# A change to a kernel

A Trainium2 kernel in raw Bass. Each change is traced through the code before it is run; then its result is given, and at the end why.

## The inputs

From the reference program:

~~~python
D_MODEL = 2048
BATCH = 1
SEQ = 256
DEPTH = 1
D_RNN = 2048
N_RNN_BLOCKS = 8
RNN_BLOCK = D_RNN // N_RNN_BLOCKS
CONV_WIDTH = 4
LRU_C = 8.0
N_Q_HEADS = 32
N_KV_HEADS = 4
HEAD_DIM = 64
Q_GROUP = N_Q_HEADS // N_KV_HEADS
WINDOW = 128
ATTN_BLOCK = 128
ROPE_THETA = 10000.0
D_FF = 4 * D_MODEL
RMS_EPS = 1e-6
NEG_INF = -1e30
IN_SPLITS = (D_RNN, D_RNN, N_Q_HEADS * HEAD_DIM, N_KV_HEADS * HEAD_DIM, N_KV_HEADS * HEAD_DIM, D_MODEL, D_MODEL)
IN_OFFSETS = tuple(int(o) for o in np.cumsum(IN_SPLITS)[:-1])
D_IN = int(sum(IN_SPLITS))
Q_CHUNK = 128
A_CONFIGS = ((128, 1), (512, 4), (2048, 16))
N_A_GROUPS = len(A_CONFIGS)
A_HEADS_PER_GROUP = 4
A_HEADS = N_A_GROUPS * A_HEADS_PER_GROUP
A_BLOCK = 128
B_HEADS = 8
MOBA_BLOCK = 256
MOBA_TOPK = 3
C_KV_HEADS = 3
C_GROUP = 4
C_HEADS = C_KV_HEADS * C_GROUP
CMP_STRIDE = 16
CMP_LEN = 2 * CMP_STRIDE
CMP_HIDDEN = 128
SLC_BLOCK = 64
SLC_TOPN = 16
WIN = 512
FORCE_SCORE = 1e9
N_HEADS = A_HEADS + B_HEADS + C_HEADS
def setup_inputs(seed=0):
    out = dict(first_inputs(seed))
    for name, value in second_inputs(seed + 1).items():
        if name != "x":
            out[name + "_2"] = value
    return out
def setup_inputs(seed=0):
    import zlib
    import numpy as np
    out = dict(_drawn_inputs(seed))
    spreads = {}
    factors = {'b_rg_a': 8.0,
     'b_rg_x': 8.0,
     'attn_sinks': 3.353,
     'norm_attn_2': 4.933,
     'conv_b_2': 6.184,
     'norm_mlp_2': 5.65}
    for name, (base, spread) in spreads.items():
        noise = np.random.default_rng([zlib.crc32(name.encode()), seed]).standard_normal(out[name].shape)
        drawn = base * np.exp(spread * noise) if base else spread * noise
        out[name] = __import__('jax').numpy.asarray(drawn.astype(out[name].dtype))
    for name, factor in factors.items():
        out[name] = (out[name] * factor).astype(out[name].dtype)
    return out
~~~

## The kernel

This version passes the check below. Parts that the changes do not touch are left out, as marked.

~~~python
from contextlib import ExitStack
import concourse.bass as bass
import numpy as np
from concourse import mybir
F32 = mybir.dt.float32
F32R = mybir.dt.float32r
I32 = mybir.dt.int32
ALU = mybir.AluOpType
ACT = mybir.ActivationFunctionType
AX = mybir.AxisListType
P = 128
S = 256
D = 2048
NC_D = D // P
EPS = 1e-6
HD = 64
QS = HD ** -0.5
NEG = -1e30
SUB = 16
HALF = SUB // 2
# ... lines 21 to 27 left out
SC = 384
JOB_C, JOB_A, JOB_B = 0, 12, 16
N_CMP = S // 16 - 1
CMP_LEN = 32
KV_C = 3
# ... lines 33 to 38 left out
U0, N_UNITS, T0 = {}, 0, {}
_t = 0
for _name, _n, _ in STREAM:
    U0[_name], T0[_name] = N_UNITS, _t
# ... lines 43 to 55 left out
        self.eng, self.sem, self.base, self.i, self.per, self.k = eng, sem, 0, 0, 0, 0
    def begin(self, i, per):
        self.i, self.per, self.k = i, per, 0
# ... lines 59 to 61 left out
    def flush(self):
        self.base, self.k = self.base + self.k, 0
    def mark(self, ins):
        self.k += 1
        ins.then_inc(self.sem, 1)
        return self.base + self.i * self.per + self.k
    def wait(self, value):
        self.eng.wait_ge(self.sem, value)
# ... lines 70 to 73 left out
def windows(t, part, n_part, col, dims):
    a = t[part:part + n_part, col:col + 1]
    return bass.AP(a.tensor, a.offset, [list(a.ap[0])] + [list(d) for d in dims])
def program(nc, dram):
    with ExitStack() as ctx:
        top = [(nc.sbuf_base + 31) // 32 * 32]
        def place(name, shape, dtype=F32, at=None):
            size = int(np.prod(shape[1:])) * 4
            off = top[0] if at is None else at
            if at is None:
                top[0] += (size + 31) // 32 * 32
            return nc.alloc_sbuf_tensor_at(name, shape, dtype, offset=off)
# ... lines 86 to 90 left out
        KB = 1024
        w_raw = place("w_raw", [P, 2, SUB * P])
        w2 = place("w2", [P, 4, 2, HALF * P], F32R)
        w_hi, w_lo = w2[:, :, 0, :], w2[:, :, 1, :]
        x = place("x", [P, NC_D, S])
        h2 = place("h2", [P, NC_D, 2, S], F32R)
        h_hi, h_lo = h2[:, :, 0, :], h2[:, :, 1, :]
        reg_d = region(64 * KB)
        reg_c = region(16 * KB)
# ... lines 100 to 108 left out
        gates = place("gates", [P, 2 * NC_D, S], at=reg_d + 32 * KB)
# ... lines 110 to 132 left out
        vv = place("vv", [P, 2, S], at=reg_e)
# ... lines 134 to 139 left out
        bias_a = place("bias_a", [P, 3, SC], at=reg_e + 9 * KB + 256)
# ... lines 141 to 155 stand in the diff
        bias_b = place("bias_b", [P, 3, SC], at=reg_k)
        par = place("par", [P, N_PARAM])
        const = place("const", [P, N_CONST])
        ones = place("ones", [P, P])
        tmp_all = place("tmp", [P, 6, 264])
        tmp = [tmp_all[:, j, :] for j in range(6)]
# ... lines 162 to 167 left out
        low = place("low", [P, 2, S], at=reg_k + 3 * KB)
        sinks = place("sinks", [P, 32])
# ... lines 170 to 175 stand in the diff
        pos_i = place("pos_i", [P, S], I32, at=reg_c)
        pos = place("pos", [P, S], at=reg_c + KB)
# ... lines 178 to 184 left out
        PS = ctx.enter_context(nc.psum_tensor("PS", [P, 8, 512], F32))
        def sem(name):
            return ctx.enter_context(nc.semaphore(name))
        def pcol(name, c, width=1):
            return par[:, bass.ds(PARAM_COLS[name] + c, width)]
        par_landed = sem("par_landed")
        small_landed = sem("small_landed")
        x_landed = [sem(f"x_landed{k}") for k in range(4)]
        late_landed = sem("late_landed")
        w_landed = [sem(f"w_landed{s}") for s in range(2)]
        hi_ready = sem("hi_ready")
        lo_ready = sem("lo_ready")
        half_done = sem("half_done")
        acc_free = sem("acc_free")
# ... lines 199 to 201 left out
        sq_ready = sem("sq_ready")
# ... lines 203 to 206 left out
        h_hi_ready = sem("h_hi_ready")
        h_ready = sem("h_ready")
        raw_hi = sem("raw_hi")
# ... lines 210 to 218 stand in the diff
        rows_mm = sem("rows_mm")
# ... lines 220 to 231 left out
        rg_evac = sem("rg_evac")
# ... lines 233 to 239 left out
        yr_ready = sem("yr_ready")
# ... lines 241 to 292 left out
        def units_done(u):
            return 4 + 2 * u + 2
        block = ctx.enter_context(nc.Block())
        @block.sync
        def _(sp):
# ... lines 298 to 363 left out
            for g in range(4):
                own = slice(4 * g, 4 * g + 4)
                sp.wait_ge(x_new, 32 + 4 * g + 4)
                sp.dma_start(dram["out"][:, own, :], qy[:, own, :]).then_inc(out_stored, 16)
            sp.wait_ge(out_stored, 64)
# ... lines 369 to 400 stand in the diff
            def add_squares(norm):
                n = NC_D * norm
                pool.wait_ge(sums_ready, norm)
                pool.wait_ge(sq_ready, n + 1)
                pool.tensor_copy(sq_sum[:], tmp[0][:, 0:S]).then_inc(ss_step, 1)
                def add(c, s):
                    pool.wait_ge(sq_ready, n + c + 1)
                    pool.wait_ge(ss_step, 2 + n + c)
                    pool.tensor_tensor(sq_sum[:], sq_sum[:], tmp[s][:, 0:S], ALU.add).then_inc(ss_step, 1)
# ... lines 410 to 502 left out
        def _(pe):
# ... lines 504 to 601 left out
            def pair_v(name, i, first, odd):
# ... lines 603 to 608 left out
                for s in range(2):
                    for hf in range(2):
                        pe.wait_ge(lo_ready, 4 + 2 * (U0[name] + 2 * i + s) + hf + 1)
                        for k in range(HALF // 2):
                            w0, w1 = (w[:, 2 * s + hf, k * S:(k + 1) * S] for w in (w_hi, w_lo))
                            c = HALF * s + HALF // 2 * hf + k
                            for th in range(2):
                                acc = PS[:, 5 * odd + th, 0:S]
# ... lines 617 to 619 left out
                                mm = pe.matmul(acc, a1, w0, start=False, stop=c == NC_D - 1)
                        mm.then_inc(half_done, 1)
            def sum_features(norm):
# ... lines 623 to 628 stand in the diff
                pe.matmul(PS[:, 7, 0:S], ones[:], sq_sum[:], start=True, stop=False)
# ... lines 630 to 633 left out
                pe.wait_ge(sq_ready, NC_D * (norm + 1))
                pe.matmul(PS[:, 7, 0:S], ones[:], tmp[1][:, 0:S], start=False, stop=True).then_inc(sums_ready, 1)
            def add_square(norm, c):
# ... lines 637 to 639 left out
                pe.wait_ge(sq_ready, NC_D * norm + c + 1)
                mm = pe.matmul(PS[:, 7, 0:S], ones[:], tmp[c % 2][:, 0:S], start=c == 0, stop=c == NC_D - 1)
                mm.then_inc(ss_step if c < NC_D - 1 else sums_ready, 1)
            def keep_busy(n, a, b):
                for _ in range(n):
                    pe.matmul(PS[:, 6, :], a, b, start=True, stop=True)
# ... lines 646 to 655 stand in the diff
                    s, hf = hx // 2, hx % 2
                    u = U0["RG"] + 2 * bh + s
                    pe.wait_ge(lo_ready, 4 + 2 * u + hf + 1)
# ... lines 659 to 665 stand in the diff
                                r0, r1 = (r[:, 8 * bh + 4 * hf + 2 * b + kk, :] for r in (d_hi, d_lo))
                                pe.matmul(acc, w0, r0, start=kk == 0, stop=False)
# ... lines 668 to 674 stand in the diff
                pe.wait_ge(rope_done, c + 1)
                pe.matmul(PS[:, 6 + s, 0:S], rot_t, tmp[s][:, 0:S], start=True, stop=True).then_inc(rot_ready, 1)
# ... lines 677 to 683 stand in the diff
            pair_v("V", 0, True, 1)
            def scores1(gp, tile):
# ... lines 686 to 690 left out
                for e in range(2):
                    lo, up = HD * e, HD * e + HD
                    mm = pe.matmul(PS[:, 2 + e, P:SC], q1s[lo:up, P:S], kt[lo:up, gp, :], start=True, stop=True)
                mm.then_inc(s1_ready, 1)
            def turn1(tile):
                pe.wait_ge(p1_ready, tile + 1)
                pe.wait_ge(pt1_ready, 2 + 2 * tile)
                for e in range(2):
                    for b in range(3):
                        mm = pe.transpose(PS[:, 4 + e, b * P:(b + 1) * P], sb1[:, e, b * P:(b + 1) * P], ident)
# ... lines 701 to 744 left out
            for var in range(4):
                mm = pe.matmul(PS[0:32, 2 + var, :], table[:], onehot[:, var, :], start=True, stop=True)
                if var < 3:
# ... lines 748 to 754 stand in the diff
            keep_busy(16, u_hi[:, 0, 0:P], u2[:, 0].rearrange("p a b -> p (a b)"))
# ... lines 756 to 762 stand in the diff
            for j in range(CMP_LEN):
                for br in range(2):
                    lo, up = HD * br, HD * br + HD
                    mm = pe.matmul(PS[:, 2 + br, 0:KV_C * N_CMP], cw1[lo:up, j, :],
                                   kpe[lo:up].rearrange("p v n j -> p (v n) j")[:, :, j],
                                   start=j == 0, stop=j == CMP_LEN - 1)
            mm.then_inc(hid_mm, 1)
# ... lines 770 to 772 left out
            for kv in range(KV_C):
                mm = pe.matmul(PS[0:N_CMP, 7, kv * HD:(kv + 1) * HD], hid[:, 1, kv * N_CMP:(kv + 1) * N_CMP],
# ... lines 775 to 936 left out
            for h in range(NC_D // 2):
                pe.wait_ge(acc_free, T0["OB"] + max(2, 2 * h))
                pe.wait_ge(lo_ready, 4 + 2 * U0["OB"] + h + 1)
                for j in range(2):
                    acc = PS[:, 2 * (h % 2) + j, 0:S]
                    for k in range(SUB_B):
                        sub = SUB_B * j + k
                        w0, w1 = (w[:, h % 4, sub * P:(sub + 1) * P] for w in (w_hi, w_lo))
                        pe.matmul(acc, w0, h_hi[:, 6 + k, :], start=k == 0, stop=False)
                        pe.matmul(acc, w0, h_lo[:, 6 + k, :], start=False, stop=False)
                        mm = pe.matmul(acc, w1, h_hi[:, 6 + k, :], start=False, stop=k == SUB_B - 1)
                mm.then_inc(half_done, 1)
            for hx in range(2):
                product(f"FU{hx}", 44, f2, ready=None if hx else (h_ready, 4 + 3 * NC_D),
                        norm=None if hx else 5)
                product2(f"FD{hx}", 16, u2, (u_ready, 2 + 2 * FF1_H + FF2_H * hx), subs=DN2_SUB)
            sum_features(6)
# ... lines 954 to 959 left out
        def run_pairs(eng, name, trips, body, peel=False, link=None, per=0):
# ... lines 961 to 976 left out
        def _(act):
# ... lines 978 to 983 left out
            def half_hi(pair, s, hf, subs):
                n0, n1 = split_sizes(subs)
                n, off = (n0, 0) if hf == 0 else (n1, n0)
                if hf == 0:
                    act.wait_ge(w_landed[s], 16 * pair + 16)
                act.wait_ge(half_done, 4 * pair + 2 * s + hf + 1)
                act.activation(w_hi[:, 2 * s + hf, 0:n * P], w_raw[:, s, off * P:(off + n) * P], ACT.Copy)\
                    .then_inc(hi_ready, 1)
# ... lines 992 to 995 left out
            def next_hi(pair, s, subs, hf=None):
                at = (pair, 1) if s == 0 else (pair + 1, 0)
                for k in (0, 1) if hf is None else (hf,):
                    if subs:
                        half_hi(*at, k, subs)
# ... lines 1001 to 1030 left out
            def round_h(gain):
                with act.Fori(0, NC_D // 4) as i:
                    for s in range(4):
                        c = 4 * i + s
                        act.wait_ge(hv_ready, n_hv[0] + c + 1)
# ... lines 1036 to 1058 stand in the diff
                act.activation(d_hi[:, c, :], xr[:, c, :], ACT.Copy).then_inc(xr_hi, 1)
            def x_lower(c, s):
                act.wait_ge(half_done, units_done(U0["X"] + c))
                act.wait_ge(xr_ready, c + 1)
                act.activation(tmp[s][:, 3:3 + S], PS[:, s, S:2 * S], ACT.Copy).then_inc(x_low, 1)
            def tap(c, s):
# ... lines 1065 to 1112 stand in the diff
            act.preload_act_table(ACT.Exp)
            act.wait_ge(xr_lo, NC_D)
            def rope_in(c, s):
                act.wait_ge(half_done, units_done(U0["Q"] + c))
                act.wait_ge(rope_done, c + 1)
                act.activation(tmp[s][:, 0:S], PS[:, s, S:2 * S], ACT.Copy).then_inc(low_ready, 1)
            act.wait_ge(rg_evac, 2 + 8)
            with act.Fori(0, 8) as i:
                for s in range(2):
# ... lines 1122 to 1127 left out
                    act.activation(tmp[4 + s][:, 0:S], gates[:, c, :], ACT.Tanh).then_inc(lru_act, 1)
# ... lines 1129 to 1131 left out
            act.activation(gates[:, 0:NC_D, :], gates[:, 0:NC_D, :], ACT.Sqrt).then_inc(lru_mult, 1)
            rope_in(16, 0)
            next_hi(U0["Q"] // 2 + 8, 1, SUB)
# ... lines 1135 to 1142 stand in the diff
                act.activation(d_hi[:, c, :], tmp[4 + s][:, 0:S], ACT.Copy).then_inc(y_hi, 1)
            def body(i, n):
                for s in range(2):
                    c = 2 * i + s
                    first = isinstance(i, int)
# ... lines 1148 to 1167 stand in the diff
                act.wait_ge(o1_ready, 2 + tile)
                for e in range(2):
                    act.activation(pt1[:, e, :], PS[:, 4 + e, 0:SC], ACT.Copy).then_inc(pt1_ready, 1)
# ... lines 1171 to 1194 left out
            def body(i, n):
                for s in range(2):
# ... lines 1197 to 1202 stand in the diff
            def body(i, n):
                for s in range(2):
# ... lines 1205 to 1210 stand in the diff
            run_pairs(act, "MA", 8, body)
            act.preload_act_table(ACT.Sqrt)
# ... lines 1213 to 1251 left out
                def body(i, n):
                    for s in range(2):
                        c, name = 2 * i + s, f"DN{hx}"
                        pair = U0[name] // 2 + 2 * i + s
                        next_hi(pair, 0, n)
                        next_hi(pair, 1, n)
                        if hx:
                            act.wait_ge(acc_free, 2 + T0[name] + c + 1)
                            branch_square(c, s)
                            branch_gain("norm_mlp_post", c)
# ... lines 1262 to 1444 left out
                    def body(i, n):
                        for s in range(2):
                            pair = U0["FD0"] // 2 + 2 * i + s
                            next_hi(pair, 0, DN2_SUB)
                            next_hi(pair, 1, n if s else DN2_SUB)
# ... lines 1450 to 1452 left out
                    def body(i, n):
                        for s in range(2):
                            pair = U0["FD1"] // 2 + 2 * i + s
                            next_hi(pair, 0, DN2_SUB)
                            next_hi(pair, 1, n if s else DN2_SUB)
                            square_x("FD1", 2 * i + s, s)
                            act.activation(qy[:, 2 * i + s, :], x[:, 2 * i + s, :], ACT.Identity,
                                           scale=pcol("norm_final_2", 2 * i + s)).then_inc(out_scaled, 1)
# ... lines 1461 to 1464 left out
        def _(dve):
# ... lines 1466 to 1479 left out
            def half_lo(pair, s, hf, subs):
                n0, n1 = split_sizes(subs)
                n, off = (n0, 0) if hf == 0 else (n1, n0)
                slot = 2 * s + hf
                dve.wait_ge(hi_ready, 4 * pair + 2 * s + hf + 1)
                tt(w_lo[:, slot, 0:n * P], w_raw[:, s, off * P:(off + n) * P],
                   w_hi[:, slot, 0:n * P].bitcast(F32), ALU.subtract).then_inc(lo_ready, 1)
            def next_lo(pair, s, subs, hf=None):
                at = (pair, 1) if s == 0 else (pair + 1, 0)
                for k in (0, 1) if hf is None else (hf,):
                    if subs:
                        half_lo(*at, k, subs)
            def merge(out, s):
                return dve.tensor_reduce(out, PS[:, s, :].rearrange("p (a b) -> p b a", a=2), AX.X, ALU.add)
            n_norm, n_h, n_b = [0], [0], [0]
            rstd = tmp[3][:, 0:S]
# ... lines 1496 to 1503 stand in the diff
                bufs = [4, 0]
                def scaled(p, b):
                    dve.wait_ge(h_ready, n_h[0] + 2 * p + 2)
# ... lines 1507 to 1534 left out
            def add_branch(next_gain=None):
# ... lines 1536 to 1561 left out
                    add(NC_D // 2 - 1)
# ... lines 1563 to 1569 stand in the diff
                tt(w_lo[:, 2 * s + hf, :], w_raw[:, s, hf * HALF * P:(hf + 1) * HALF * P],
# ... lines 1571 to 1645 stand in the diff
            tap2 = link.mark(stt(last_t, tmp[1][:, 2:2 + S], conv_w(15, 2), last_t, ALU.mult, ALU.add))
            conv_lo(NC_D - 2)
            link.wait(tap2)
            link(stt(last_t, tmp[1][:, 1:1 + S], conv_w(15, 1), last_t, ALU.mult, ALU.add))
# ... lines 1650 to 1656 stand in the diff
            link(tt(lam[:, 4, :], lam[:, 2, :], lam[:, 3, :], ALU.mult))
# ... lines 1658 to 1661 left out
            link(stt(lam[:, 6, :], lam[:, 6, :], 1.0, lam[:, 4, :], ALU.add, ALU.mult))
# ... lines 1663 to 1669 stand in the diff
            c3 = float(np.float32(TWO_PI - c1 - c2))
# ... lines 1671 to 1675 left out
            for dst, turn in ((2, 0.0), (3, 0.25)):
# ... lines 1677 to 1680 left out
                link(stt(ang[:, dst, :], ang[:, 1, :], -c2, ang[:, dst, :], ALU.mult, ALU.add))
# ... lines 1682 to 1695 stand in the diff
            def gated_x(c):
                tt(gates[:, NC_D + c, :], gates[:, NC_D + c, :], xr[:, c, :], ALU.mult)
# ... lines 1698 to 1713 stand in the diff
                    next_lo(U0["Q"] // 2 + i, s, SUB)
# ... lines 1715 to 1718 left out
                    if more is False or not isinstance(i, int) or s:
                        dve.wait_ge(acc_free, 2 + T0["Q"] + c)
# ... lines 1721 to 1733 left out
            dve.wait_ge(acc_free, 2 + T0["Q"] + 16)
            rope(15, 1, qy[:, 15, :])
            join_q(16, 0)
# ... lines 1737 to 1743 stand in the diff
            def y_part(c, s):
                dve.wait_ge(y_hi, c + 1)
                tt(d_lo[:, c, :], tmp[4 + s][:, 0:S], d_hi[:, c, :].bitcast(F32), ALU.subtract).then_inc(y_lo, 1)
            def input(c):
                tt(gates[:, NC_D + c, :], gates[:, NC_D + c, :], gates[:, c, :], ALU.mult).then_inc(lru_in, 1)
            def recur(c, s):
# ... lines 1750 to 1758 stand in the diff
            def body(i, more):
                for s in range(2):
                    c, pair = 2 * i + s, U0["Y"] // 2 + i
                    first = more and isinstance(i, int)
                    next_lo(pair, s, SUB, 0)
                    recur(c, s)
# ... lines 1765 to 1772 stand in the diff
                        gate_y(c - 1, 1 - s)
            dve.wait_ge(lru_mult, 1)
            input(0)
            body(0, True)
# ... lines 1777 to 1784 stand in the diff
            next_lo(U0["V"] // 2, 1, SUB, 0)
# ... lines 1786 to 1813 left out
            for gp in range(2):
# ... lines 1815 to 1836 left out
                    body(i)
# ... lines 1838 to 1847 stand in the diff
                    dve.wait_ge(half_done, units_done(U0["MR"] + c))
                    dve.wait_ge(acc_free, T0["MR"] + c + 1)
                    link(merge(tmp[2 + s][:, 0:S], s))
                    tt(gates[:, c, :], tmp[2 + s][:, 0:S], tmp[s][:, 0:S], ALU.mult).then_inc(acc_free, 1)
            run_pairs(dve, "MR", 8, body, link=link, per=2)
            def mix_part(c, s):
                dve.wait_ge(mix_hi, c + 1)
                tt(d_lo[:, c, :], tmp[4 + s][:, 0:S], d_hi[:, c, :].bitcast(F32), ALU.subtract).then_inc(mix_lo, 1)
# ... lines 1856 to 1861 stand in the diff
                    if not isinstance(i, int) or i + s:
# ... lines 1863 to 1868 left out
                    tt(tmp[4 + s][:, 0:S], tmp[2][:, 0:S], gates[:, c, :], ALU.add).then_inc(mix_ready, 1)
            run_pairs(dve, "MA", 8, body, peel=True, link=link, per=2)
            mix_part(NC_D - 1, 1)
            def body(i, n):
                for s in range(2):
                    c = 2 * i + s
                    next_lo(U0["O"] // 2 + i, s, n)
                    dve.wait_ge(half_done, units_done(U0["O"] + c))
                    merge(qy[:, c, :], s).then_inc(acc_free, 1)
# ... lines 1878 to 1927 left out
                def body(i, n):
                    for s in range(2):
                        next_lo(U0[name] // 2 + i, s, n if s else subs_of[name])
# ... lines 1931 to 2110 left out
                def body(i, n):
                    for s in range(2):
                        c = 2 * i + s
                        pair = U0[name] // 2 + 2 * i + s
                        next_lo(pair, 0, subs_of[name])
                        next_lo(pair, 1, n if s else subs_of[name])
                        dve.wait_ge(half_done, units_done(2 * pair + 1))
                        link(tt(x[:, c, :], PS[:, s, S:2 * S], x[:, c, :], ALU.add))
                        tt(x[:, c, :], PS[:, s, 0:S], x[:, c, :], ALU.add).then_inc(acc_free, 1)
# ... lines 2120 to 2170 left out
        first = m % HD < HD // 2
# ... lines 2172 to 2223 left out
    for hx in range(2):
# ... lines 2225 to 2253 left out
    for hx in range(2):
# ... lines 2255 to 2272 left out
~~~

## The check

Each version is built for the chip and then run in the instruction-level simulator with its race detector on. The run must end, and the outputs must be finite and agree with the reference within bounds. A version can fail by a data race, a semaphore race, a deadlock, NaN or inf, wrong values, a read of memory that it has not written, or a refusal by the build. The simulator fills memory that was never written with NaN and refuses most reads of bytes that still belong to an earlier tile.

## Change 1, to the kernel above

~~~diff
--- before.py
+++ after.py
@@ -141,15 +141,14 @@
         sbc = place("sbc", [P, 2, 2, N_CMP], at=reg_e + 14 * KB)
         cmask = place("cmask", [P, 2, 2, N_CMP], at=reg_e + 14 * KB + 256)
         x_sq = place("x_sq", [P, NC_D, S], at=reg_d)
-        r2 = place("r2", [P, NC_D, 2, S], F32R, at=reg_d + 32 * KB)
-        r_hi, r_lo = r2[:, :, 0, :], r2[:, :, 1, :]
-        ht = place("ht", [P, 4, S], at=reg_c + 10 * KB)
         f2 = place("f2", [P, NC_D, 2, S], F32R, at=reg_c)
         f_hi, f_lo = f2[:, :, 0, :], f2[:, :, 1, :]
         reg_k = region(5 * KB)
         kt = place("kt", [P, 2, S], at=reg_k)
         sq_sum = place("sq_sum", [P, S], at=reg_k)
         rstd2 = place("rstd2", [P, S], at=reg_k + 2 * KB)
+        rstd_x = place("rstd_x", [P, S], at=reg_k + KB)
+        rstd_g = place("rstd_g", [P, S], at=reg_k + 3 * KB)
         cos = place("cos", [P, S], at=reg_k + 2 * KB)
         sin = place("sin", [P, S], at=reg_k + 3 * KB)
         is_reset = place("is_reset", [P, S], at=reg_k + 4 * KB)
@@ -170,6 +169,7 @@
         sp8 = place("sp8", [P, NC_D])
         eps = place("eps", [P, 1])
         small = place("small", [P, 64])
+        rstd_tok = place("rstd_tok", [P, 8])
         assert top[0] <= nc.sbuf_usable_end, (top[0], nc.sbuf_usable_end)
         ident = const[:, C_ID:C_ID + P]
         rot_t = const[:, C_ROT:C_ROT + P]
@@ -210,9 +210,12 @@
         raw_lo = sem("raw_lo")
         x_low = sem("x_low")
         x_scaled = sem("x_scaled")
-        rstd_ready = sem("rstd_ready")
-        ht_scaled = sem("ht_scaled")
-        ht_ready = sem("ht_ready")
+        y_low = sem("y_low")
+        y_scaled = sem("y_scaled")
+        gate_scaled = sem("gate_scaled")
+        tok_sums = sem("tok_sums")
+        tok_std = sem("tok_std")
+        tok_ready = sem("tok_ready")
         gain_scaled = sem("gain_scaled")
         branch_scaled = sem("branch_scaled")
         x_new = sem("x_new")
@@ -369,32 +372,10 @@
         @block.gpsimd
         def _(pool):
             pool.sem_inc(ss_step, 2)
-            for k in range(4):
-                own = slice(4 * k, 4 * k + 4)
-                pool.wait_ge(x_landed[k], 16)
-                pool.tensor_tensor(x_sq[:, own, :], x[:, own, :], x[:, own, :], ALU.mult).then_inc(sq_ready, 4)
+            pool.wait_ge(x_landed[3], 16)
             pool.dma_start(const[:], dram["const"]).then_inc(small_landed, 16)
             pool.dma_start(pos_i[:], dram["pos"].partition_broadcast(P)).then_inc(small_landed, 16)
             pool.dma_start(sinks[:], dram["sinks"].partition_broadcast(P)).then_inc(small_landed, 16)
-            def scaled_h(c):
-                pool.wait_ge(h_ready, c + 1)
-                pool.tensor_tensor(ht[:, c % 4, :], x[:, c, :], rstd2[:], ALU.mult).then_inc(ht_scaled, 1)
-            def gain_h(c):
-                pool.wait_ge(ht_scaled, c + 1)
-                pool.tensor_scalar(ht[:, c % 4, :], ht[:, c % 4, :], pcol("norm_mix_pre", c), None, ALU.mult)                    .then_inc(ht_ready, 1)
-            def lower_h(c):
-                pool.wait_ge(h_hi_ready, c + 1)
-                pool.tensor_tensor(h_lo[:, c, :], ht[:, c % 4, :], h_hi[:, c, :].bitcast(F32), ALU.subtract).then_inc(h_ready, 1)
-            pool.wait_ge(rstd_ready, 1)
-            scaled_h(0)
-            scaled_h(1)
-            gain_h(0)
-            for c in range(NC_D):
-                if c + 2 < NC_D:
-                    scaled_h(c + 2)
-                if c + 1 < NC_D:
-                    gain_h(c + 1)
-                lower_h(c)
             def free_last_square(norm):
                 pool.wait_ge(sums_ready, norm + 1)
                 pool.sem_inc(ss_step, 1)
@@ -623,6 +604,9 @@
                 if norm == 0:
                     pe.wait_ge(ss_step, 2 + NC_D)
                     pe.matmul(PS[:, 7, 0:S], ones[:], sq_sum[:], start=True, stop=True).then_inc(sums_ready, 1)
+                    for th in range(2):
+                        mm = pe.matmul(PS[:, 6, th:th + 1], sq_sum[:, th * P:(th + 1) * P], ones[:, 0:1], start=True, stop=True)
+                    mm.then_inc(tok_sums, 1)
                     return
                 pe.wait_ge(ss_step, 2 + NC_D * (norm + 1) - 1)
                 pe.wait_ge(std_ready, norm)
@@ -646,10 +630,9 @@
             def x_sums(i, s):
                 if isinstance(i, int) and s == 0:
                     sum_features(0)
-            pe.wait_ge(hi_ready, 1)
-            keep_busy(4, w_hi[:, 0, 0:P], w_hi[:, 0, 0:2 * S])
-            product("X", 16, r2, ready=(raw_lo, 0), mid=x_sums, joint=2)
-            pe.wait_ge(acc_free, 2 + T0["Q"])
+            pe.wait_ge(raw_lo, 1)
+            keep_busy(12, h_hi[:, 0, 0:P], h2[:, 0].rearrange("p a b -> p (a b)"))
+            product("X", 16, h2, ready=(raw_lo, 0), mid=x_sums, joint=2)
             with pe.Fori(0, 2) as bh:
                 pe.wait_ge(xr_lo, 8 * bh + 8)
                 for hx in range(4):
@@ -659,7 +642,7 @@
                     pe.wait_ge(rg_evac, 4 * bh + hx + 1)
                     for b in range(2):
                         for m in range(2):
-                            acc = PS[:, 2 * hf + b, m * S:(m + 1) * S]
+                            acc = PS[:, 2 + 2 * hf + b, m * S:(m + 1) * S]
                             for kk in range(2):
                                 sub = (b * 2 + m) * 2 + kk
                                 w0, w1 = (w[:, 2 * s + hf, sub * P:(sub + 1) * P] for w in (w_hi, w_lo))
@@ -668,7 +651,6 @@
                                 pe.matmul(acc, w0, r1, start=False, stop=False)
                                 mm = pe.matmul(acc, w1, r0, start=False, stop=kk == 1)
                     mm.then_inc(half_done, 1)
-            pe.wait_ge(rg_evac, 2 + 8)
             pe.wait_ge(small_landed, 48)
             def rotate(c, s):
                 pe.wait_ge(acc_free, 2 + T0["Q"] + c + 1)
@@ -677,7 +659,6 @@
             def rotate_mid(i, s):
                 if not (isinstance(i, int) and s == 0):
                     rotate(2 * i + s - 1, 1 - s)
-            pe.wait_ge(h_ready, 4 + NC_D)
             product("Q", 18, h2, mid=rotate_mid, peel=True)
             rotate(17, 1)
             product("Y", 16, h2)
@@ -748,7 +729,7 @@
                     keep_busy(3, d_hi[:, 0, 0:P], d2[:, 0].rearrange("p a b -> p (a b)"))
             mm.then_inc(rows_mm, 1)
             for hx in range(2):
-                product(f"UP{hx}", 32, h2, ready=None if hx else (h_ready, 4 + NC_D),
+                product(f"UP{hx}", 32, h2, ready=None if hx else (h_ready, 4),
                         norm=None if hx else 2, joint=3 if hx == 0 else 0)
                 product2(f"DN{hx}", 16, u2, (u_ready, 2 + FF1_H * hx))
             sum_features(3)
@@ -756,7 +737,7 @@
             for c in range(NC_D):
                 add_square(4, c)
             keep_busy(12, u_hi[:, 0, 0:P], u2[:, 0].rearrange("p a b -> p (a b)"))
-            product("C2", 12, h2, ready=(h_ready, 4 + 2 * NC_D), joint=3)
+            product("C2", 12, h2, ready=(h_ready, 4 + NC_D), joint=3)
             pair_v("VC", 0, True, 0)
             pe.wait_ge(consts2_landed, 64)
             pe.wait_ge(kpe_ready, KV_C)
@@ -1036,23 +1017,29 @@
                         act.activation(h_hi[:, c, :], tmp[(4, 5, 0, 1)[s]][:, 0:S], ACT.Identity, scale=pcol(gain, c))\
                             .then_inc(h_hi_ready, 1)
                 n_hv[0] += NC_D
-            def raw_high(c):
-                act.activation(r_hi[:, c, :], x[:, c, :], ACT.Identity, scale=pcol("norm_mix_pre", c)).then_inc(raw_hi, 1)
+            def raw_high(k):
+                act.wait_ge(x_landed[k], 16)
+                for c in range(4 * k, 4 * k + 4):
+                    act.activation(h_hi[:, c, :], x[:, c, :], ACT.Identity, scale=pcol("norm_mix_pre", c)).then_inc(raw_hi, 1)
+            def first_weights_hi(s, hf):
+                act.wait_ge(w_landed[s], 16)
+                act.activation(w_hi[:, 2 * s + hf, :], w_raw[:, s, hf * HALF * P:(hf + 1) * HALF * P], ACT.Copy)\
+                    .then_inc(hi_ready, 1)
+            def x_square(k):
+                own = slice(4 * k, 4 * k + 4)
+                act.activation(x_sq[:, own, :], x[:, own, :], ACT.Square).then_inc(sq_ready, 4)
             act.preload_act_table(ACT.Sqrt)
             act.wait_ge(par_landed, 16)
-            for k in range(2):
-                act.wait_ge(x_landed[k], 16)
-                for c in range(4 * k, 4 * k + 4):
-                    raw_high(c)
-            for hf in range(2):
-                for s in range(2):
-                    act.wait_ge(w_landed[s], 16)
-                    act.activation(w_hi[:, 2 * s + hf, :], w_raw[:, s, hf * HALF * P:(hf + 1) * HALF * P], ACT.Copy)\
-                        .then_inc(hi_ready, 1)
-            for k in range(2, 4):
-                act.wait_ge(x_landed[k], 16)
-                for c in range(4 * k, 4 * k + 4):
-                    raw_high(c)
+            raw_high(0)
+            raw_high(1)
+            first_weights_hi(0, 0)
+            x_square(0)
+            for s, hf in ((1, 0), (0, 1), (1, 1)):
+                first_weights_hi(s, hf)
+            raw_high(2)
+            raw_high(3)
+            for k in range(1, 4):
+                x_square(k)
             n_sq[0] += NC_D
             def conv_hi(c):
                 act.wait_ge(xr_ready, 2 + c + 1)
@@ -1065,48 +1052,45 @@
                 act.wait_ge(x_scaled, c + 1)
                 act.activation(tmp[2 + s][:, 0:S], tmp[s][:, 3:3 + S], ACT.Identity, scale=pcol("conv_w", 4 * c + 3),
                                bias=pcol("conv_b", c)).then_inc(tap_ready, 1)
-            def round_h_x(c, slot):
-                act.wait_ge(ht_ready, c + 1)
-                act.activation(h_hi[:, c, :], ht[:, slot, :], ACT.Copy).then_inc(h_hi_ready, 1)
-            def body(i, first=False, last=False):
+            def body(i):
                 for s in range(2):
                     c, pair = 2 * i + s, U0["X"] // 2 + i
-                    more = not last or s == 0
-                    if not first:
-                        x_lower(c, s)
-                        if more:
-                            half_hi(pair + 1, s, 0, SUB)
+                    x_lower(c, s)
+                    half_hi(pair + 1, s, 0, SUB)
                     tap(c, s)
-                    if more and (not first or s):
-                        half_hi(pair + 1, s, 1, SUB)
-                    if not first or s:
-                        conv_hi(c - 1)
-                    round_h_x(c, 2 * (i % 2) + s)
+                    half_hi(pair + 1, s, 1, SUB)
+                    conv_hi(c - 1)
             half_hi(1, 0, 0, SUB)
             x_lower(0, 0)
             half_hi(1, 0, 1, SUB)
             x_lower(1, 1)
             half_hi(1, 1, 0, SUB)
             deviation()
+            act.wait_ge(tok_sums, 1)
+            act.activation(rstd_tok[:, 0:2], PS[:, 6, 0:2], ACT.Sqrt, bias=eps[:, 0:1], scale=1.0 / D).then_inc(tok_std, 1)
             act.wait_ge(lam_exp_in, 1)
             act.activation(lam[:, 2, :], lam[:, 1, :], ACT.Exp).then_inc(lam_exp, 1)
-            body(0, first=True)
-            for i in range(1, 7):
+            tap(0, 0)
+            half_hi(1, 1, 1, SUB)
+            tap(1, 1)
+            conv_hi(0)
+            for i in range(1, 8):
                 body(i)
-            body(7, last=True)
+            act.preload_act_table(ACT.Sigmoid)
             conv_hi(NC_D - 1)
-            act.preload_act_table(ACT.Sigmoid)
-            with act.Fori(0, 2) as bh:
+            for bh in range(2):
                 for mat in range(2):
                     u, pair = U0["RG"] + 2 * bh + mat, U0["RG"] // 2 + bh
-                    next_hi(pair, mat, SUB)
                     for hf in range(2):
                         act.wait_ge(half_done, 4 + 2 * u + hf + 1)
                         for t in range(4):
                             c = 8 * bh + 4 * hf + t
-                            ins = act.activation(gates[:, 16 * mat + c, :], PS[:, 2 * hf + t // 2, t % 2 * S:(t % 2 + 1) * S],
+                            bank = 2 + 2 * hf + t // 2
+                            ins = act.activation(gates[:, 16 * mat + c, :], PS[:, bank, t % 2 * S:(t % 2 + 1) * S],
                                                  ACT.Sigmoid, bias=pcol("b_rg_x" if mat else "b_rg_a", c))
                         ins.then_inc(rg_evac, 1)
+                        if bh == 0 or mat == 0:
+                            half_hi(pair + 1, mat, hf, SUB)
             act.wait_ge(ang_ready, 1)
             act.activation(sin[:], ang[:, 2, :], ACT.Sin)
             act.activation(cos[:], ang[:, 3, :], ACT.Sin).then_inc(rope_tab, 1)
@@ -1135,8 +1119,12 @@
             act.preload_act_table(ACT.Gelu_apprx_tanh)
             rope_in(17, 1)
             act.wait_ge(rope_done, 2 + 18)
+            def y_lower(c, s):
+                act.wait_ge(half_done, units_done(U0["Y"] + c))
+                act.wait_ge(yr_ready, c + 1)
+                act.activation(tmp[s][:, 0:S], PS[:, s, S:2 * S], ACT.Copy).then_inc(y_low, 1)
             def gelu(c, s):
-                act.wait_ge(acc_free, 2 + T0["Y"] + c + 1)
+                act.wait_ge(y_scaled, c + 1)
                 act.activation(tmp[s][:, 0:S], tmp[s][:, 0:S], ACT.Gelu_apprx_tanh).then_inc(gelu_ready, 1)
             def round_y(c, s):
                 act.wait_ge(yr_ready, 2 + c + 1)
@@ -1148,20 +1136,25 @@
                     next_hi(U0["Y"] // 2 + i, s, n, 0)
                     if not first:
                         round_y(c - 2, s)
+                    if not first or s:
+                        y_lower(c - 1, 1 - s)
                     next_hi(U0["Y"] // 2 + i, s, n, 1)
                     if not first or s:
                         gelu(c - 1, 1 - s)
             run_pairs(act, "Y", 8, body, peel=True)
             next_hi(U0["V"] // 2, 0, SUB, 0)
             round_y(NC_D - 2, 0)
+            y_lower(NC_D - 1, 1)
             gelu(NC_D - 1, 1)
             next_hi(U0["V"] // 2, 0, SUB, 1)
             next_hi(U0["V"] // 2, 1, SUB, 0)
             round_y(NC_D - 1, 1)
             next_hi(U0["V"] // 2, 1, SUB, 1)
+            act.wait_ge(tok_ready, 1)
             act.wait_ge(half_done, units_done(U0["V"] + 1))
             for th in range(2):
-                act.activation(vv[:, th, :], PS[:, 5 + th, 0:S], ACT.Copy).then_inc(acc_free, 1)
+                act.activation(vv[:, th, :], PS[:, 5 + th, 0:S], ACT.Identity, scale=rstd_tok[:, 2 + th:3 + th])\
+                    .then_inc(acc_free, 1)
             act.preload_act_table(ACT.Exp)
             def copy_pt1(tile):
                 act.wait_ge(t1_ready, 2 + tile + 1)
@@ -1197,6 +1190,7 @@
                     c = 2 * i + s
                     next_hi(U0["MR"] // 2 + i, s, n)
                     act.wait_ge(acc_free, T0["MR"] + c + 1)
+                    act.wait_ge(gate_scaled, 2 * i + 2)
                     act.activation(tmp[s][:, 0:S], gates[:, c, :], ACT.Sigmoid).then_inc(sg_ready, 1)
                     act.activation(h_hi[:, c, :], qy[:, c, :], ACT.Copy).then_inc(ya_hi, 1)
             run_pairs(act, "MR", 8, body)
@@ -1205,6 +1199,7 @@
                     c = 2 * i + s
                     next_hi(U0["MA"] // 2 + i, s, n)
                     act.wait_ge(acc_free, T0["MA"] + c + 1)
+                    act.wait_ge(gate_scaled, NC_D + 2 * i + 2)
                     act.activation(tmp[s][:, 0:S], gates[:, NC_D + c, :], ACT.Sigmoid).then_inc(sg_ready, 1)
                     act.wait_ge(mix_ready, c + 1)
                     act.activation(d_hi[:, c, :], tmp[4 + s][:, 0:S], ACT.Copy).then_inc(mix_hi, 1)
@@ -1496,8 +1491,8 @@
             def inverse_deviation(out=rstd):
                 n_norm[0] += 1
                 dve.wait_ge(std_ready, n_norm[0])
-                dve.reciprocal(out, tmp[2][:, 0:S]).then_inc(rstd_ready, 1)
-                dve.wait_ge(rstd_ready, n_norm[0])
+                link(dve.reciprocal(out, tmp[2][:, 0:S]))
+                link.flush()
             rstd_twice = windows(tmp[3], 0, P, 0, [[0, 2], [1, S]])
             def normalise(gain, mid=None):
                 inverse_deviation()
@@ -1563,7 +1558,7 @@
                 n_b[0] += NC_D
             def raw_lower(c):
                 dve.wait_ge(raw_hi, c + 1)
-                stt(r_lo[:, c, :], x[:, c, :], pcol("norm_mix_pre", c), r_hi[:, c, :].bitcast(F32),
+                stt(h_lo[:, c, :], x[:, c, :], pcol("norm_mix_pre", c), h_hi[:, c, :].bitcast(F32),
                     ALU.mult, ALU.subtract).then_inc(raw_lo, 1)
             def first_weights(s, hf):
                 dve.wait_ge(hi_ready, 2 * hf + s + 1)
@@ -1571,75 +1566,66 @@
                    w_hi[:, 2 * s + hf, :].bitcast(F32), ALU.subtract).then_inc(lo_ready, 1)
             for c in range(8):
                 raw_lower(c)
-            first_weights(0, 0)
-            first_weights(1, 0)
+            for hf in range(2):
+                for s in range(2):
+                    first_weights(s, hf)
+            for c in range(8, NC_D):
+                raw_lower(c)
             dve.wait_ge(sq_ready, 8)
-            add_1 = link.mark(tt(x_sq[:, 0:4, :], x_sq[:, 0:4, :], x_sq[:, 4:8, :], ALU.add))
-            first_weights(0, 1)
-            first_weights(1, 1)
-            for c in range(8, 12):
-                raw_lower(c)
-            link.wait(add_1)
+            link(tt(x_sq[:, 0:4, :], x_sq[:, 0:4, :], x_sq[:, 4:8, :], ALU.add))
             dve.wait_ge(sq_ready, 12)
-            add_2 = link.mark(tt(x_sq[:, 0:4, :], x_sq[:, 0:4, :], x_sq[:, 8:12, :], ALU.add))
-            for c in range(12, NC_D):
-                raw_lower(c)
-            link.wait(add_2)
+            link(tt(x_sq[:, 0:4, :], x_sq[:, 0:4, :], x_sq[:, 8:12, :], ALU.add))
             dve.wait_ge(sq_ready, 16)
             link(tt(x_sq[:, 0:4, :], x_sq[:, 0:4, :], x_sq[:, 12:16, :], ALU.add))
             link(tt(x_sq[:, 0:2, :], x_sq[:, 0:2, :], x_sq[:, 2:4, :], ALU.add))
             tt(sq_sum[:], x_sq[:, 0, :], x_sq[:, 1, :], ALU.add).then_inc(ss_step, NC_D)
-            n_h[0] += NC_D
             def conv_lo(c):
                 dve.wait_ge(xr_hi, c + 1)
                 tt(d_lo[:, c, :], xr[:, c, :], d_hi[:, c, :].bitcast(F32), ALU.subtract).then_inc(xr_lo, 1)
-            def join_x_halves(c, s):
+            def join_halves(c, s):
                 dve.wait_ge(x_low, c + 1)
                 pad = tmp[s][:, 3:3 + S]
-                return tt(pad, PS[:, s, 0:S], pad, ALU.add)
+                tt(pad, PS[:, s, 0:S], pad, ALU.add).then_inc(acc_free, 1)
             def scale_x(c, s):
                 pad = tmp[s][:, 3:3 + S]
-                tt(pad, pad, rstd2[:], ALU.mult).then_inc(x_scaled, 1)
+                dve.wait_ge(acc_free, 2 + T0["X"] + c + 1)
+                tt(pad, pad, rstd_x[:], ALU.mult).then_inc(x_scaled, 1)
             def conv_w(c, k):
                 return pcol("conv_w", 4 * c + k)
-            def body(i, last=False):
+            def body(i):
                 for s in range(2):
                     c, pair = 2 * i + s, U0["X"] // 2 + i
                     pad, t2 = tmp[1 - s], tmp[3 - s][:, 0:S]
-                    more = not last or s == 0
-                    join_x_halves(c, s).then_inc(acc_free, 1)
+                    join_halves(c, s)
                     dve.wait_ge(tap_ready, c)
                     tap2 = link.mark(stt(t2, pad[:, 2:2 + S], conv_w(c - 1, 2), t2, ALU.mult, ALU.add))
-                    if more:
-                        half_lo(pair + 1, s, 0, SUB)
-                    dve.wait_ge(acc_free, 2 + T0["X"] + c + 1)
+                    half_lo(pair + 1, s, 0, SUB)
                     scale_x(c, s)
                     link.wait(tap2)
                     tap1 = link.mark(stt(t2, pad[:, 1:1 + S], conv_w(c - 1, 1), t2, ALU.mult, ALU.add))
                     conv_lo(c - 2)
-                    if more:
-                        half_lo(pair + 1, s, 1, SUB)
+                    half_lo(pair + 1, s, 1, SUB)
                     link.wait(tap1)
                     stt(xr[:, c - 1, :], pad[:, 0:S], conv_w(c - 1, 0), t2, ALU.mult, ALU.add).then_inc(xr_ready, 1)
-            join_x_halves(0, 0).then_inc(acc_free, 1)
+            join_halves(0, 0)
             half_lo(1, 0, 0, SUB)
-            join_x_halves(1, 1).then_inc(acc_free, 1)
+            join_halves(1, 1)
             half_lo(1, 0, 1, SUB)
             half_lo(1, 1, 0, SUB)
-            inverse_deviation(rstd2[:])
+            inverse_deviation(rstd_x[:])
             scale_x(0, 0)
             scale_x(1, 1)
             half_lo(1, 1, 1, SUB)
+            dve.wait_ge(tok_std, 1)
+            dve.reciprocal(rstd_tok[:, 2:4], rstd_tok[:, 0:2]).then_inc(tok_ready, 1)
             dve.wait_ge(tap_ready, 1)
             link(stt(tmp[2][:, 0:S], tmp[0][:, 2:2 + S], conv_w(0, 2), tmp[2][:, 0:S], ALU.mult, ALU.add))
             link(stt(tmp[2][:, 0:S], tmp[0][:, 1:1 + S], conv_w(0, 1), tmp[2][:, 0:S], ALU.mult, ALU.add))
             stt(xr[:, 0, :], tmp[0][:, 0:S], conv_w(0, 0), tmp[2][:, 0:S], ALU.mult, ALU.add).then_inc(xr_ready, 1)
             link.flush()
-            with dve.Fori(1, 7) as i:
+            with dve.Fori(1, 8) as i:
                 link.begin(i - 1, 4)
                 body(i)
-            link.begin(6, 4)
-            body(7, last=True)
             link.end(7)
             last_t = tmp[3][:, 0:S]
             dve.wait_ge(tap_ready, NC_D)
@@ -1650,7 +1636,6 @@
             stt(xr[:, 15, :], tmp[1][:, 0:S], conv_w(15, 0), last_t, ALU.mult, ALU.add).then_inc(xr_ready, 1)
             link.flush()
             conv_lo(NC_D - 1)
-            next_lo(U0["RG"] // 2, 0, SUB)
             dve.wait_ge(lam_exp, 1)
             link(ts(lam[:, 3, :], lam[:, 2, :], 2.0, None, ALU.add))
             link(dve.reciprocal(lam[:, 3, :], lam[:, 3, :]))
@@ -1663,7 +1648,7 @@
             link(ts(lam[:, 7, :], lam[:, 0, :], 0.0, 0.5, ALU.max, ALU.mult))
             link(tt(lam[:, 6, :], lam[:, 6, :], lam[:, 7, :], ALU.add))
             link(ts(sp8[:], lam[:, 6, :], 16.0, None, ALU.mult))
-            next_lo(U0["RG"] // 2, 1, SUB)
+            half_lo(U0["RG"] // 2 + 1, 0, 0, SUB)
             TWO_PI = 2 * np.pi
             c1 = 6.28125
             c2 = float(np.float32(np.round((TWO_PI - c1) * 2 ** 21) / 2 ** 21))
@@ -1682,14 +1667,18 @@
                 link(stt(ang[:, dst, :], ang[:, 1, :], -c3, ang[:, dst, :], ALU.mult, ALU.add))
                 if turn:
                     link(ts(ang[:, dst, :], ang[:, dst, :], np.pi / 2, None, ALU.add))
+                else:
+                    half_lo(U0["RG"] // 2 + 1, 0, 1, SUB)
                 ins = ts(ang[:, dst, :], ang[:, dst, :], edge, -edge, ALU.min, ALU.max)
                 if not turn:
                     link(ins)
             ins.then_inc(ang_ready, 1)
+            half_lo(U0["RG"] // 2 + 1, 1, 0, SUB)
             link(ts(is_reset[:], pos[:], 0.0, RESET, ALU.is_equal, ALU.mult))
             link.flush()
-            next_lo(U0["RG"] // 2 + 1, 0, SUB)
-            next_lo(U0["RG"] // 2 + 1, 1, SUB)
+            half_lo(U0["RG"] // 2 + 1, 1, 1, SUB)
+            half_lo(U0["Q"] // 2, 0, 0, SUB)
+            half_lo(U0["Q"] // 2, 0, 1, SUB)
             def log_decay(c):
                 r = gates[:, c, :]
                 stt(r, r, sp8[:, bass.ds(c, 1)], is_reset[:], ALU.mult, ALU.add).then_inc(lru_log, 1)
@@ -1698,16 +1687,21 @@
             def decay(c, s):
                 dve.wait_ge(lru_act, c + 1)
                 stt(gates[:, c, :], a_sq[:, c, :], 1.0, tmp[4 + s][:, 0:S], ALU.add, ALU.mult).then_inc(lru_pre, 1)
-            def rope(c, s, out):
+            def rope(c, s, out, last=False):
                 dve.wait_ge(rope_done, 2 + c)
                 link(tt(tmp[2][:, 0:S], tmp[s][:, 0:S], cos[:], ALU.mult))
                 dve.wait_ge(rot_ready, c + 1)
                 link(tt(tmp[3][:, 0:S], PS[:, 6 + s, 0:S], sin[:], ALU.mult))
+                if last:
+                    link(dve.tensor_copy(rstd_g[:], rstd_x[:]))
                 tt(out, tmp[2][:, 0:S], tmp[3][:, 0:S], ALU.add).then_inc(rope_done, 1)
             def join_q(c, s):
                 dve.wait_ge(low_ready, c + 1)
                 tt(tmp[s][:, 0:S], PS[:, s, 0:S], tmp[s][:, 0:S], ALU.add).then_inc(acc_free, 1)
             dve.wait_ge(rope_tab, 1)
+            tt(cos[:], cos[:], rstd_x[:], ALU.mult)
+            link(tt(sin[:], sin[:], rstd_x[:], ALU.mult))
+            link.flush()
             def body(i, more):
                 for s in range(2):
                     c = 2 * i + s
@@ -1737,7 +1731,7 @@
             next_lo(U0["Q"] // 2 + 8, 1, SUB)
             for t in range(2):
                 dve.wait_ge(acc_free, 2 + T0["Q"] + 17 + t)
-                rope(16 + t, t, kt[:, t, :])
+                rope(16 + t, t, kt[:, t, :], last=t == 1)
                 if t == 0:
                     join_q(17, 1)
             link.flush()
@@ -1750,9 +1744,12 @@
                 dve.wait_ge(yr_ready, c + 1)
                 dve.wait_ge(lru_in, c + 1)
                 dve.tensor_tensor_scan(tmp[2 + s][:, 0:S], a_lru[:, c, :], gates[:, NC_D + c, :], 0.0, ALU.mult, ALU.add)
-            def merge_y(c, s):
-                dve.wait_ge(half_done, units_done(U0["Y"] + c))
-                merge(tmp[s][:, 0:S], s).then_inc(acc_free, 1)
+            def join_y(c, s):
+                dve.wait_ge(y_low, c + 1)
+                tt(tmp[s][:, 0:S], PS[:, s, 0:S], tmp[s][:, 0:S], ALU.add).then_inc(acc_free, 1)
+            def scale_y(c, s):
+                dve.wait_ge(acc_free, 2 + T0["Y"] + c + 1)
+                tt(tmp[s][:, 0:S], tmp[s][:, 0:S], rstd_g[:], ALU.mult).then_inc(y_scaled, 1)
             def gate_y(c, s):
                 dve.wait_ge(gelu_ready, c + 1)
                 tt(tmp[4 + s][:, 0:S], tmp[2 + s][:, 0:S], tmp[s][:, 0:S], ALU.mult).then_inc(yr_ready, 1)
@@ -1765,8 +1762,10 @@
                     if more or s == 0:
                         input(c + 1)
                     if not first or s:
-                        merge_y(c - 1, 1 - s)
+                        join_y(c - 1, 1 - s)
                     next_lo(pair, s, SUB, 1)
+                    if not first or s:
+                        scale_y(c - 1, 1 - s)
                     if not first:
                         y_part(c - 2, s)
                     if not first or s:
@@ -1777,8 +1776,9 @@
             with dve.Fori(1, 7) as i:
                 body(i, True)
             body(7, False)
-            merge_y(NC_D - 1, 1)
+            join_y(NC_D - 1, 1)
             next_lo(U0["V"] // 2, 0, SUB, 0)
+            scale_y(NC_D - 1, 1)
             y_part(NC_D - 2, 0)
             gate_y(NC_D - 1, 1)
             next_lo(U0["V"] // 2, 0, SUB, 1)
@@ -1838,10 +1838,17 @@
                 link.end(8)
             out1(15)
             dve.memset(table[32:33, :], NEG).then_inc(table_ready, 1)
+            def scale_gates(p):
+                dve.wait_ge(acc_free, 2 + T0["MR"])
+                own = bass.ds(2 * p, 2)
+                tt(gates[:, own, :], gates[:, own, :], windows(rstd_g, 0, P, 0, [[0, 2], [1, S]]), ALU.mult)                    .then_inc(gate_scaled, 2)
+            scale_gates(0)
             def body(i, n):
                 for s in range(2):
                     c = 2 * i + s
                     next_lo(U0["MR"] // 2 + i, s, n)
+                    if s == 0:
+                        scale_gates(i + 1)
                     dve.wait_ge(ya_hi, c + 1)
                     tt(h_lo[:, c, :], qy[:, c, :], h_hi[:, c, :].bitcast(F32), ALU.subtract).then_inc(ya_lo, 1)
                     dve.wait_ge(sg_ready, c + 1)
@@ -1856,6 +1863,8 @@
             def body(i, n):
                 for s in range(2):
                     c = 2 * i + s
+                    if s == 0 and not isinstance(i, int):
+                        scale_gates(8 + i)
                     next_lo(U0["MA"] // 2 + i, s, n)
                     dve.wait_ge(sg_ready, NC_D + c + 1)
                     dve.wait_ge(half_done, units_done(U0["MA"] + c))
~~~

### Trace

1. The diff, in order.
- Placement: `r2`, `ht` go; `rstd_x` at `reg_k + KB`, `rstd_g` at `reg_k + 3 * KB`, `rstd_tok` [P, 8] arrive.
- Semaphores: `rstd_ready`, `ht_scaled`, `ht_ready` go; six new ones arrive.
- Pool: squares and the whole `scaled_h`/`gain_h`/`lower_h` chain go.
- PE: token sums into bank 6; X reads `h2`; RG moves to banks 2-5; three waits go; the `ready` bases of UP and C2 drop by NC_D.
- ACT: raw halves go into `h_hi`, squares move here, RG loop unrolled, `y_lower`, scaled `vv`, `gate_scaled` waits.
- DVE: `inverse_deviation` uses `link`; raw low goes into `h_lo`; `n_h[0] += NC_D` goes; cos/sin scaled; `rstd_g` copy; `join_y`/`scale_y`; `scale_gates`.

2. Does `rstd_x` survive as long as it is read? It covers reg_k bytes 1024-2047: clear of `sq_sum` (0-1023), `cos` (2048-3071), `sin` (3072-4095), but it is `kt[:, 1, :]`. The writer of `kt[:, 1, :]` is `rope(17, 1, kt[:, 1, :], last=True)`. There the product with `sin` is linked, then `link(dve.tensor_copy(rstd_g[:], rstd_x[:]))` waits, and only then is `out` written. Thus `sin` is read before `rstd_g` overwrites it, and `rstd_x` is copied before `kt` overwrites it. Whether `low` or `bias_b`, which share `rstd_g` bytes, are written before the last `scale_gates` stands in lines left out.

3. cos and sin: `tt(cos[:], ...)` carries no increment; `link(tt(sin[:], ...))` follows. The Trainium skill gives VectorE a strict FIFO, but warns that a same-engine read after write needs a semaphore or one intervening op. Here the linked sin operation both follows cos on the FIFO and is waited on, so cos is finished before `rope(0)` reads it.

4. Start of X. ACT writes `h_hi` chunks 0-7, then weights in order (0,0),(1,0),(0,1),(1,1). DVE waits `2 * hf + s + 1` = 1, 2, 3, 4 in that order, matching. `raw_lower(c)` waits `raw_hi` c+1. ACT's `sq_ready` climbs 4, 8, 12, 16; the three adds wait 8, 12, 16. `x_square(0)` needs x_landed[0], already waited on in `raw_high(0)`. `keep_busy(12, ...)` reads `h2[:, 0]` after `raw_lo >= 1`, when both halves of chunk 0 exist. Operands total 512 columns, one bank.

5. Token sums. PE writes bank 6 columns 0 and 1 after the busy matmuls on the same engine, and increments `tok_sums`; ACT waits and reads with `eps`. Is bank 6 rewritten during the read? The next writer is `rotate(0, 0)`, which waits for `rope_done`/`acc_free` of Q, reached on ACT's and DVE's streams only after the RG evacuation, later in ACT's order. DVE waits `tok_std`, writes columns 2-3, and ACT waits `tok_ready` before scaling `vv`. Closed.

6. X loop. First DVE trip i=1: c=2, 3, pair 1; `half_lo(pair + 1)` is pair 2; pair 1 was done before the loop in all four halves on both engines. Middle i=4: c=8, 9, pair 5. Last i=7: pair 8, which is RG's first pair. Marks are two per s, so 4 per trip, with `begin(i - 1, 4)` and `end(7)`: consistent. ACT unrolls the same 1..7.

7. RG. With RG pair 0 converted in step 6, bh=0 converts RG pair 1 in order (0,0),(0,1),(1,0),(1,1). bh=1 with mat=0 converts (0,0),(0,1) of Q pair 0. DVE calls `half_lo` for exactly these six in that order. The (1, x) halves of Q pair 0 come from `next_lo(U0["Q"] // 2 + i, 0, ...)`, since s=0 maps to `(pair, 1)`. PE writes banks 2-5 (2+2*hf+b), ACT reads `2 + 2 * hf + t // 2`: equal. X and Q use banks 0 and 1, so dropping the `acc_free` and `rg_evac` waits leaves no shared bank here. Is there a cycle through `ang_ready`? DVE posts it after the RG pair 1 halves (0,0),(0,1), whose ACT partners precede ACT's wait for `ang_ready`. No cycle.

8. Y. `y_lower(c)` waits `yr_ready, c + 1`; for c=2 that is 3, i.e. base 2 plus `gate_y(0)`, which last read tmp[0]. `join_y` waits `y_low`, `scale_y` waits `acc_free` 2+T0+c+1, and `gelu` waits `y_scaled`. Ordered.

9. Gates. `scale_gates(0)`, then p = i+1 for i = 0..7 gives p 0-8; MA adds 8+i for register i = 1..7, giving p 9-15. ACT's last wait is 16 + 14 + 2 = 32 = 16 calls of 2. This requires MA's last trip to have a register i; `run_pairs` is left out, but ACT's Y body under the same helper skips `round_y` for an integer i and only 14 and 15 follow the loop, which fits a register last trip.

10. Now `h_ready`, whose producer lost a block. In the old kernel `scaled_h(4)` waited for 5 although `lower_h(0)` is the first increment needed, so the semaphore starts at 4. Old contributions: `lower_h` 16 in the first norm, then 16 each for UP's norm, C2's norm and the norm for FU. The old bases show the ledger:
- UP0: 4 + 16, after the first norm.
- C2: 4 + 32, after UP's norm.
- FU0: 4 + 48, after C2's norm.

11. The change removes `lower_h` and also `n_h[0] += NC_D`, so DVE's own waits shift by 16. It edits UP0 to `(h_ready, 4)` and C2 to `(h_ready, 4 + NC_D)`. Is FU0 shifted too? The unchanged line reads `ready=None if hx else (h_ready, 4 + 3 * NC_D)`, and no hunk touches it. Is `ready` a base to which chunk counts are added, rather than a final value? `ready=(raw_lo, 0)` for X would be no wait at all as a final value, and UP0's `(h_ready, 4)` would be met at the start, so it is a base.

12. Values in the new version: start 4; after UP's norm 20; after C2's norm 36; after the norm for FU 52. FU0 waits for values above 4 + 48 = 52. Could left-out code add 16 before FU? Then the old count before FU would have been 68, and old FU0 would have passed its waits before its operands were written; the old kernel passes, so its base of 52 was the true count. Nothing added supplies 16 more: the only new semaphores are separate names, and `raw_lower` increments `raw_lo`.

13. Consequence: PE stops at the first chunk of FU0. No `half_done` follows for FU0, so ACT and DVE stop at their weight-slot waits, `x_new` never reaches 32 + 4 for the store, and `sp.wait_ge(x_new, 32 + 4 * g + 4)` never passes. The semaphores are runtime counters in raw Bass, so the stop shows when the kernel runs.

14. Weighing: the FU0 wait fails on every schedule. The possible overlap of `rstd_g` with left-out users of reg_k is only possible. All other changed handshakes traced close. The forecast is a hang in the second layer's feed-forward product, because one `h_ready` base was not lowered by NC_D.

Verdict before the run: it deadlocks (chance of passing: 4 in 100).

### Result

The version deadlocked.

~~~text
DeadlockException: Deadlock detected!
simulate(): machine quiescent with 42 timeline(s) still parked — deadlock:
  core 0 I-10045: parked on SemWait { wait: SyncWait { sync_type: semaphore, id: 118, ant_name: Some("sums_ready"), wait_mode: sem_ge_imm, wait_value: Some(6), wait_reg: None }, receive_overhead_ns: 8 }
  core 0 I-13682: parked on SemWait { wait: SyncWait { sync_type: semaphore, id: 119, ant_name: Some("std_ready"), wait_mode: sem_ge_imm, wait_value: Some(6), wait_reg: None }, receive_overhead_ns: 7 }
  core 0 I-14445: parked on SemWait { wait: SyncWait { sync_type: semaphore, id: 110, ant_name: Some("lo_ready"), wait_mode: sem_ge_reg, wait_value: None, wait_reg: Some("SP_tmp_870") }, receive_overhead_ns: 0 }
  core 0 I-1450: parked on SemWait { wait: SyncWait { sync_type: semaphore, id: 118, ant_name: Some("sums_ready"), wait_mode: sem_ge_imm, wait_value: Some(6), wait_reg: None }, receive_overhead_ns: 8 }
  core 0 I-6919: parked on SemWait { wait: SyncWait { sync_type: semaphore, id: 122, ant_name: Some("h_ready"), wait_mode: sem_ge_imm, wait_value: Some(53), wait_reg: None }, receive_overhead_ns: 29 }
[cut]
~~~

## Trying a fix

Steps 10 to 12 of the trace found this fault. The parked `h_ready` wait for 53 is FU0's first chunk, base 4 + 3 * NC_D = 52 plus one, while the count ends at 52. The waits on `sums_ready` and `std_ready` for 6 and on `lo_ready` likely follow from it. The base must drop by NC_D.

~~~diff
--- before.py
+++ after.py
@@ -929,5 +929,5 @@
                 mm.then_inc(half_done, 1)
             for hx in range(2):
-                product(f"FU{hx}", 44, f2, ready=None if hx else (h_ready, 4 + 3 * NC_D),
+                product(f"FU{hx}", 44, f2, ready=None if hx else (h_ready, 4 + 2 * NC_D),
                         norm=None if hx else 5)
                 product2(f"FD{hx}", 16, u2, (u_ready, 2 + 2 * FF1_H + FF2_H * hx), subs=DN2_SUB)
~~~

With base 36, FU0 waits for 37 to 52, the counts that its own norm supplies, as UP0 and C2 already do with 4 and 20. No printed `h_ready` base then keeps the old count. The risks are a left-out wait with an old base, and an overlap of `rstd_g` with left-out users of its bytes, which the hang could have hidden. The parked matmul came late in the kernel, so most earlier handshakes have already run. Chance of passing: 86 in 100.

The patched version passed the check.

The patched version passed in the simulator (it was not run on a chip), which confirms the base as the cause and shows no second fault behind it. The patch cures the fault: FU0 again waits for its own norm's chunks, from 37 to 52. It gives up no overlap and no part of the change, and the printed code shows no other base to mend. That the other parked waits follow from this one was a guess at left-out lines.

## Why change 1 failed

The rule is from the code's arithmetic: a wait for a phase's own increments, on a counter that runs across phases, has to use as its base the count that the earlier phases leave. Before the change, the 16 increments of `lower_h` supplied the third NC_D in FU0's base. A chip would hang as well (not run): the debugging page of the Trainium skill lists unsatisfiable semaphore waits as a cause of hangs.

The trace in hindsight. The trace's forecast of a deadlock was right, and steps 11 and 12 decided it.

Step 13 is likely wrong on where the others stop. It has "ACT and DVE stop at their weight-slot waits", but one of the parked waits on `sums_ready` and the one on `std_ready` are the deviation handshake (likely ACT and DVE). Its SP wait on `x_new` is likely not reached, as an `SP_tmp` wait on `lo_ready` is parked.

Step 12 inferred the left-out producers from the old base, and the result bears that out. Step 9 leaned on the left-out `run_pairs`; the run got past MA. Step 2's doubt about `low` and `bias_b` over `rstd_g` is settled for the simulator by the patched version, which keeps that layout and passes.

To carry over. When a change adds or removes a group of increments on a semaphore that is counted across phases, recompute the base of every later wait on it, down to the last consumer, including those no hunk touches.
